# A change to a kernel

A Trainium2 kernel in raw Bass. Each change is traced through the code before it is run; then its result is given, and at the end why.

## The inputs

From the reference program:

~~~python
D_MODEL = 1024
BATCH = 1
SEQ = 256
DEPTH = 4
N_MIXERS = 3
HEAD_DIM = 64
RMS_EPS = 1e-6
NSA_HEADS = 16
NSA_GROUPS = 4
NSA_REP = NSA_HEADS // NSA_GROUPS
NSA_KV = NSA_GROUPS * HEAD_DIM
CMP_BLOCK = 32
CMP_STRIDE = 16
CMP_HIDDEN = 256
SLC_BLOCK = 64
SLC_TOPK = 16
WINDOW = 512
WIN_QBLOCK = 128
NSA_Q_CHUNK = 64
NSA_IN = NSA_HEADS * HEAD_DIM + 6 * NSA_KV + 3 * NSA_HEADS
NSA_SPLITS = [NSA_HEADS * HEAD_DIM + i * NSA_KV for i in range(7)]
MOBA_HEADS = 16
MOBA_BLOCK = 256
MOBA_TOPK = 3
MOBA_Q_CHUNK = 32
CONV_WIDTH = 3
D_FF = -(-8 * D_MODEL // (3 * 256)) * 256
DEPTH_2 = 2
MEM_LEN = 256
N_MIXERS_2 = 2
N_LAYERS_A = (DEPTH_2 + 1) // 2
N_LAYERS_B = DEPTH_2 // 2
MEM_HEADS = 4
MEM_HEAD_DIM = 128
MEM_W = MEM_HEADS * MEM_HEAD_DIM
CHUNK = 128
A_WIDTH = D_MODEL
A_GROUPS = 8
A_GROUP_DIM = A_WIDTH // A_GROUPS
MLA_HEADS = 8
Q_LORA = 512
KV_LORA = 256
NOPE_DIM = 128
ROPE_DIM = 64
V_DIM = 128
QK_DIM = NOPE_DIM + ROPE_DIM
ROPE_BASE = 10000.0
Q_BLOCK = 128
def setup_inputs(seed=0):
    out = dict(first_inputs(seed))
    for name, value in second_inputs(seed + 1).items():
        if name != "x":
            out[name + "_2"] = value
    return out
def setup_inputs(seed=0):
    import zlib
    import numpy as np
    out = dict(_drawn_inputs(seed))
    spreads = {}
    factors = {'mem_norm_g_2': 3.344,
     'mem_qn_g_2': 4.887,
     'mem_kn_g_2': 3.466,
     'a_ln_b_2': 2.711,
     'b_q_norm_g_2': 3.79,
     'b_qn_g_2': 3.256,
     'b_kn_g_2': 5.362,
     'moe_b_group_2': 3.065,
     'moe_b_expert_2': 3.12}
    for name, (base, spread) in spreads.items():
        noise = np.random.default_rng([zlib.crc32(name.encode()), seed]).standard_normal(out[name].shape)
        drawn = base * np.exp(spread * noise) if base else spread * noise
        out[name] = __import__('jax').numpy.asarray(drawn.astype(out[name].dtype))
    for name, factor in factors.items():
        out[name] = (out[name] * factor).astype(out[name].dtype)
    return out
~~~

## The kernel

This version passes the check below. Parts that the changes do not touch are left out, as marked.

~~~python
import math
from contextlib import ExitStack
import concourse.bass as bass
import numpy as np
from concourse import mybir
from concourse.alu_op_type import AluOpType as ALU
F32 = mybir.dt.float32
F32R = mybir.dt.float32r
BF16 = mybir.dt.bfloat16
I32 = mybir.dt.int32
ACT = mybir.ActivationFunctionType
AX = mybir.AxisListType.X
P = 128
T = 2
S = T * P
D = 1024
KD = D // P
PIECE = 2048
# ... lines 19 to 30 left out
MLA_H, NOPE, ROPE, VD = 8, 128, 64, 128
# ... lines 32 to 40 left out
class Tally:
    def __init__(self):
        self.piece = 0
        self.fill = 0
        self.at = 0
        self.readers = [[]] * 4
        self.split = 0
        self.out_base = 0
        self.split_base = 0
        self.turn = self.act_f = self.dve_f = 0
        self.chunk = self.act_z = self.dve_z = 0
        self.chunk_free = []
        self.norm = 0
        self.heads = 0
        self.h = 0
        self.outputs = 0
        self.halves = False
# ... lines 58 to 61 left out
    def flip_reader(self, act_fill_read, dve_fill_read):
        self.turn += 1
        if self.turn % 2:
            self.act_f += 1
            return "act", [(act_fill_read, self.act_f)]
        self.dve_f += 1
        return "dve", [(dve_fill_read, self.dve_f)]
    def chunk_read(self, gelu):
        self.chunk += 1
        self.act_z += 2 if gelu else 1
        self.dve_z += 0 if gelu else 1
        self.chunk_free.append((self.act_z, self.dve_z))
def build(nc, a, out):
    ctx = ExitStack()
    with ctx:
# ... lines 77 to 90 left out
        xh = sb("xh", [P, 12, S], F32R)
        xl = sb("xl", [P, 12, S], F32R)
# ... lines 93 to 136 left out
        gT = sb("gT", [P, P])
# ... lines 138 to 141 left out
        gqr = sb("gqr", [P, ROPE])
        gkr = sb("gkr", [P, ROPE])
        mbias = sb("mbias", [P, 2, 36])
        wr = z[:, :, 2608:2608 + KD * 36].rearrange("p i (k n) -> p i k n", k=KD)
        wrhl = sb("wrhl", [P, 2, KD, 72], F32R)
        wrh, wrl = wrhl[:, :, :, 0:36], wrhl[:, :, :, 36:72]
# ... lines 148 to 219 left out
        cosb = sb("cosb", [P, T, ROPE // 2])
# ... lines 221 to 232 left out
        split_tail = sem("split_tail")
# ... lines 234 to 238 left out
        h_ready = sem("h_ready")
# ... lines 240 to 252 left out
        dve_step = sem("dve_step")
# ... lines 254 to 259 left out
        small_loaded = sem("small_loaded")
# ... lines 261 to 267 left out
        router_heads = sem("router_heads")
        router_split = sem("router_split")
        angles_ready = sem("angles_ready")
        sines_ready = sem("sines_ready")
# ... lines 272 to 342 left out
            return x[:, 0:8, :].rearrange("p a b -> p (a b)")
        def over(ap, shape, *at):
            for k in at:
                ap = ap.unsqueeze(k)
            return ap.broadcast_to(shape)
        def walk(e):
            e["setup"]()
            for i in range(4):
                j = i // 3
                h_src = lambda t, k: h[:, t, k * P:(k + 1) * P]
# ... lines 353 to 357 left out
                if i % 3 == 0:
# ... lines 359 to 367 left out
                    e["gemm_in"](w_in, 0, KD, [(1536, 358)], zdst, at={2: lambda: e["nsa_gelu"](j)})
                    e["nsa_queries"](j)
# ... lines 370 to 376 stand in the diff
                    e["gemm_in"](a["moba_w_in"][0], 0, KD, [(2048, 512)], zdst)
                    e["moba_flips"](1)
                    e["moba"](a["moba_w_in"][0], (2560, 512), zdst)
                    e["prep"](lambda t, k: o_src(t, 6 + k), 2, None, "o", first=6)
                    e["gemm_out"](a["moba_w_out"][0], KD, begun=True)
                else:
# ... lines 383 to 386 left out
                    e["gemm_in"](a["conv_w_in"][0], 0, KD, [(512, 512)], zdst, between=lambda: e["conv"](0))
                    e["gemm_out"](a["conv_w_out"][0], KD, first=8, between=lambda: e["conv"](1))
                e["prep"](h_src, KD, G_FFN + 8 * i, "h")
                e["stats"](lambda t: h[:, t, :], D)
                e["glu"](11, lambda u, w, k0: a[("ffn_w_gate", "ffn_w_up")[w]][i, k0 * P:(k0 + 4) * P, bass.ds(u * FF, FF)]
# ... lines 392 to 398 stand in the diff
            e["stats"](lambda t: h[:, t, :], D)
            e["final_norm"]()
            e["gemm_in"](a["w_mem_kv_2"], 0, KD, [(0, 512)], lambda t, c, w: z[:, t, 1536 + c:1536 + c + w], back=2)
            e["gemm_in"](a["w_mem_kv_2"], 0, KD, [(512, 512)], lambda t, c, w: mv[:, t, c - 512:c - 512 + w], back=2,
                         between=lambda: e["norm_memory_keys"]())
            for i in range(2):
                e["prep"](h_src, KD, G_N1 + 8 * i, "h")
                e["stats"](lambda t: h[:, t, :], D)
                if i == 0:
# ... lines 408 to 410 left out
                    e["gemm_in"](a["a_w_in_2"][0], 0, KD, [(2048, 512)], zdst, between=lambda: e["gmlp_values"]())
                    e["gemm_in"](a["a_w_in_2"][0], 0, KD, [(0, 512)], zdst, gelu=True, between=lambda: e["gmlp_queries"]())
# ... lines 413 to 533 left out
        def flips_of_pairs(src, col, dst, n, first=0):
# ... lines 535 to 580 left out
        def plan_in(w, k0, K, chunks, dst, gelu=False, back=1, defer=False, between=None, pick=None, at={}):
# ... lines 582 to 592 left out
        nothing = lambda *x, **y: None
# ... lines 594 to 596 left out
        walk(plan | dict(gemm_in=plan_in, gemm_out=lambda w, K, **_: width_of.extend([PIECE] * (K // 2)),
                         glu=lambda units, *x, **_: width_of.extend([PIECE] * (3 * units)),
# ... lines 599 to 607 left out
        def _(sp):
            c = Tally()
            def load(n, dsts, srcs):
                wait(sp, tail_made, raw_last[n] + 1)
                for dst, src in zip(dsts, srcs):
                    sp.dma_start(dst, src).then_inc(piece_loaded[raw_slot[n]], 16)
            def gemm_in(w, k0, K, chunks, dst, gelu=False, back=1, defer=False, between=None, pick=None, at={}):
                kp = min(K, 4)
                m = kp // 2
                for c0, width in chunks:
                    for k in range(0, K, kp):
                        slot = raw_at(c.piece)[:, 0:kp * width].rearrange("p (k n) -> p k n", k=kp)
                        if pick:
                            slot = slot.rearrange("p k (n x) -> p k n x", x=P)
                            src = pick(w)[:, k:k + kp]
                        else:
                            src = w.rearrange("(k p) n -> p k n", p=P)[:, k:k + kp, c0:c0 + width]
                        load(c.piece, [slot[:, 0:m], slot[:, m:kp]], [src[:, 0:m], src[:, m:kp]])
                        c.piece += 1
            def gemm_out(w, K, first=0, between=None, begun=False):
                for k in range(0, K, 2):
                    slot = raw_at(c.piece).rearrange("p (k n) -> p k n", k=2)
                    load(c.piece, [slot[:, i, :] for i in range(2)],
# ... lines 631 to 637 stand in the diff
                        sp.dma_start(to[:, :, w, :], up(u, w, k0).rearrange("(k p) n -> p k n", p=P))\
                            .then_inc(piece_loaded[slot], 16)
                def down_piece(u, slot):
                    to = raw[:, slot, :].rearrange("p (k n) -> p k n", k=2)
                    for j in range(2):
                        sp.dma_start(to[:, j, :], down(u, j)).then_inc(piece_loaded[slot], 16)
                n = c.piece
                for i in range(2):
                    sp.wait_ge(tail_made, n + i - RING + 1)
                    gate_up_piece(0, 4 * i, (n + i) % RING)
                if loaded:
                    loaded()
                n += 2
                with sp.Fori(1, units) as u:
                    m = 3 * u + (n - 3)
                    sp.wait_ge(tail_made, m - RING + 1)
                    gate_up_piece(u, 0, n % RING)
                    sp.wait_ge(tail_made, m - RING + 2)
                    gate_up_piece(u, 4, (n + 1) % RING)
                    sp.wait_ge(tail_made, m - RING + 3)
                    down_piece(u - 1, (n + 2) % RING)
                n += 3 * (units - 1)
                sp.wait_ge(tail_made, n - RING + 1)
                down_piece(units - 1, n % RING)
                c.piece = n + 1
                c.h += 4
# ... lines 664 to 679 left out
            def late_setup():
                g = rows[:, 0, :]
                for at, src, n in ((G_FFN, a["norm_ffn"], 32), (G_N1, a["norm1_g_2"], 16),
                                   (G_N2, a["norm2_g_2"], 16), (G_CQ, a["b_q_norm_g_2"], 4),
                                   (G_CQ + 4, a["b_kv_norm_g_2"], 2)):
                    sp.dma_start(g[at:at + n, :], src.rearrange("l (k p) -> (l k) p", p=P)).then_inc(rows_loaded, 16)
                for at, src, n in ((G_MQ, a["mem_qn_g_2"], 2), (G_MK, a["mem_kn_g_2"], 2),
                                   (G_BQ, a["b_qn_g_2"][:, 0:NOPE], 1), (G_BK, a["b_kn_g_2"][:, 0:NOPE], 1),
                                   (G_BS, a["a_b_s_2"][0], 8)):
                    sp.dma_start(g[at:at + n, :], src).then_inc(rows_loaded, 16)
# ... lines 690 to 692 left out
                for at, src in ((R_POSK, a["nsa_cmp_pos_k"]), (R_POSV, a["nsa_cmp_pos_v"])):
                    sp.dma_start(g[at:at + 32, :], src.rearrange("l (j i) d -> (l j) (i d)", i=2)).then_inc(rows_loaded, 16)
            def final_norm():
                c.h += 2
            def load_memory():
# ... lines 698 to 701 left out
                for dst, src in ((final_gain, a["norm_final"].rearrange("(o n) -> o n", o=1)),
                                 (ln_gain, a["a_ln_g_2"]), (ln_bias, a["a_ln_b_2"])):
                    sp.dma_start(dst, src.broadcast_to([P, D])).then_inc(wide_loaded, 16)
# ... lines 705 to 733 left out
            wait(sp, h_ready, c.h)
# ... lines 735 to 737 left out
        def _(pe):
# ... lines 739 to 750 left out
            def four(blocks, m, free):
                for s, v in c.readers[c.at]:
                    pe.wait_ge(s, v)
                for q, b in enumerate(blocks):
                    ins = nc.tensor.transpose(bank[4 + c.at][0:m, q * P:(q + 1) * P], b, ident[:, :])
                ins.then_inc(fill_ready, 1)
                c.readers[c.at] = free
                c.fill += 1
                c.at = (c.at + 1) % 4
            def prep(src, K, gain, source, first=0):
# ... lines 761 to 766 left out
                    pe.wait_ge(dve_z_read, c.dve_z)
                elif source == "o":
                    pe.wait_ge(o_ready, c.job)
                if not first:
                    c.split_base = c.split
                    c.at = 0
                for f in range(K // 2):
                    if source == "h":
                        pe.wait_ge(h_ready, c.h - (2 if f < 2 and c.halves else 0))
                    c.split += 1
                    four([src(t, k) for k in (2 * f, 2 * f + 1) for t in range(T)], P, [(split_tail, c.split)])
            def stats(src, width):
                c.norm += 1
            def three(y, x0, x1, cols, start, stop):
                nc.tensor.matmul(y, x0, cols(head), start=start, stop=False)
                nc.tensor.matmul(y, x0, cols(tail), start=False, stop=False)
# ... lines 783 to 788 left out
            def chunk_piece(k0, K, k, width, rows=range(4), at={}):
                kp = min(K, 4)
                pair = 2 * (c.chunk % 2)
                pe.wait_ge(tail_made, c.piece + 1)
                s = c.piece % RING
                for kk in rows[0:kp]:
                    if k + kk in at:
                        at[k + kk]()
                    x = k0 + k + kk
                    if x % 2 == 0:
                        pe.wait_ge(split_tail, c.split_base + x // 2 + 1)
                    x = x % 12
                    for t in range(T):
                        ins = three(bank[pair + t][:, 0:width], xh[:, x, t * P:(t + 1) * P],
                                    xl[:, x, t * P:(t + 1) * P],
                                    lambda r: r[:, s, kk * width:(kk + 1) * width],
                                    k + kk == 0, k + kk == K - 1)
                if kk == kp - 1:
                    ins.then_inc(piece_used, 1)
                    c.piece += 1
            def gemm_in(w, k0, K, chunks, dst, gelu=False, back=1, defer=False, between=None, pick=None, at={}):
                for c0, width in chunks:
                    chunk_bank_free()
                    for k in range(0, K, min(K, 4)):
                        chunk_piece(k0, K, k, width, at=at)
                        if between and not k:
                            between()
                    c.chunk_read(gelu)
            def early_tiles(f, b, ready):
                for s, v in ready:
                    pe.wait_ge(s, v)
                if f == 0:
                    c.split_base = c.split
                for q, (k, t) in enumerate([(k, t) for k in (2 * f, 2 * f + 1) for t in range(T)]):
                    ins = nc.tensor.transpose(bank[b][:, q * P:(q + 1) * P], o[:, t, k * P:(k + 1) * P], ident[:, :])
                ins.then_inc(fill_ready, 1)
                c.fill += 1
                c.split += 1
            def out_half(k, t):
                pe.wait_ge(split_tail, c.split_base + (3 if k == 0 else k // 2 + 1))
                pe.wait_ge(tail_made, c.piece + 1)
                s = c.piece % RING
                for kk in range(2):
                    for hf in range(2):
                        ins = three(bank[2 * t + hf][:, :], xh[:, k + kk, t * P:(t + 1) * P], xl[:, k + kk, t * P:(t + 1) * P],
                                    lambda r: r[:, s, kk * 1024 + hf * 512:kk * 1024 + hf * 512 + 512], k + kk == 0, False)
# ... lines 835 to 843 left out
            def gemm_out(w, K, first=0, between=None, begun=False):
# ... lines 845 to 848 left out
                for k in range(4 if begun else 0, K, 2):
                    pe.wait_ge(split_tail, c.split_base + k // 2 + 1)
# ... lines 851 to 857 left out
                    elif between and not k:
                        late = (c.chunk - 1) % 2
                        order = [(kk, t, hf) for t in (1 - late, late) for kk in range(2) for hf in range(2)]
                    for i, (kk, t, hf) in enumerate(order):
# ... lines 862 to 864 left out
                        x = (first + k + kk) % 12
                        ins = three(bank[2 * t + hf][:, :], xh[:, x, t * P:(t + 1) * P],
                                    xl[:, x, t * P:(t + 1) * P],
                                    lambda r: r[:, s, kk * 1024 + hf * 512:kk * 1024 + hf * 512 + 512],
                                    k + kk == 0, k + kk == K - 1)
                        if final and kk == 1 and i < 7:
                            ins.then_inc(output_ready, 1)
                    ins.then_inc(piece_used, 1)
                    c.piece += 1
                    if between and not k:
# ... lines 875 to 881 stand in the diff
                        for t in range(T):
                            ins = three(bank[first + t][:, :], xh[:, k0 + kk, t * P:(t + 1) * P],
                                        xl[:, k0 + kk, t * P:(t + 1) * P],
                                        lambda r: r[:, slot, kk * 512:(kk + 1) * 512], k0 + kk == 0, k0 + kk == KD - 1)
                    ins.then_inc(piece_used, 1)
# ... lines 887 to 893 left out
                def down_piece(slot, first, final):
# ... lines 895 to 897 left out
                    for i, (j, t, hf) in enumerate(order):
# ... lines 899 to 906 left out
                                               stop=final and j == 1, skip_group_check=True)
                        if final and j == 1 and i < 7:
                            ins.then_inc(output_ready, 1)
                    ins.then_inc(piece_used, 1)
                for i in range(2):
                    pe.wait_ge(split_tail, c.split_base + 2 * i + 2)
                    pe.wait_ge(tail_made, c.piece + 1)
                    gate_up_piece(4 * i, c.piece % RING, 2)
                    c.piece += 1
                base = c.piece
                def unit(u, first):
# ... lines 918 to 1174 left out
            def moe(i):
                v0, c0 = c.unit, c.piece
                y0 = 8 * i
                def logits():
                    pe.wait_ge(router_split, 1)
                    for k in range(KD):
                        pe.wait_ge(split_tail, c.split_base + k // 2 + 1)
                        nc.tensor.matmul(bank[0][0:72, 0:S], wrhl[:, i, k, :], xh[:, k, :], start=(k == 0), stop=False)
                        ins = nc.tensor.matmul(bank[0][0:72, 0:S], wrhl[:, i, k, :], xl[:, k, :], start=False, stop=(k == KD - 1))
                    ins.then_inc(router_sums, 1)
                def scores():
                    pe.wait_ge(router_copied, i + 1)
# ... lines 1187 to 1353 left out
            walk(dict(setup=setup, late_setup=late_setup, last_setup=nothing, prep=prep, stats=stats, gemm_in=gemm_in, gemm_out=gemm_out, glu=glu,
                      load_memory=nothing, norm_memory_keys=norm_memory_keys, memory_keys=memory_keys, nsa_blocks=nsa_blocks,
# ... lines 1356 to 1362 left out
        def _(act):
            c = Tally()
            def make_head(n, width):
                act.wait_ge(piece_loaded[raw_slot[n]], 32 * raw_turn[n])
                wait(act, piece_used, n - RING + 1)
                nc.scalar.activation(head[:, n % RING, 0:width], raw_at(n)[:, 0:width], ACT.Copy).then_inc(head_made, 1)
# ... lines 1369 to 1380 left out
            def setup():
# ... lines 1382 to 1387 left out
                nc.scalar.activation(gT[:, 0:EARLY], bank[0][:, 0:EARLY], ACT.Copy).then_inc(gains_ready, 1)
                act.wait_ge(gains_ready, 1)
            def late_setup():
# ... lines 1391 to 1397 stand in the diff
                nc.scalar.activation(sinb[:, :, :], ang[:, 0, :, :], ACT.Sin)
                nc.scalar.activation(cosb[:, :, :], ang[:, 0, :, :], ACT.Sin, scale=0.5).then_inc(sines_ready, 1)
            def prep(src, K, gain, source, first=0):
                if not first:
                    c.at = 0
                if first == 12:
                    act.wait_ge(piece_used, c.piece)
                for f in range(first // 2 % 6, first // 2 % 6 + K // 2):
                    b = bank[4 + c.at]
                    act.wait_ge(fill_ready, c.fill + 1)
                    if gain is None:
                        ins = nc.scalar.activation(xh[:, 2 * f:2 * f + 2, :], b[:, :].rearrange("p (k s) -> p k s", k=2),
                                                   ACT.Copy)
                    else:
                        for i in range(2):
                            g = gain + (2 * f - first) % 12 + i
                            ins = nc.scalar.activation(xh[:, 2 * f + i, :], b[:, i * S:(i + 1) * S], ACT.Copy,
                                                       scale=gT[:, g:g + 1])
                    ins.then_inc(split_head, 1)
                    c.fill += 1
                    c.at = (c.at + 1) % 4
                    c.split += 1
# ... lines 1420 to 1422 left out
            def stats(src, width):
                wait(act, h_ready, c.h)
                for t in range(T):
                    n = T * c.norm + t
                    wait(act, squares, n - 1)
                    nc.scalar.activation(junk[:, t, 0:width], src(t), ACT.Square, accum_out=ss[:, n:n + 1]).then_inc(squares, 1)
                c.norm += 1
            def chunk_out(norm, chunk, dst, gelu):
# ... lines 1431 to 1434 left out
                for t in range(T if gelu else 1):
                    r = T * norm + t
                    y = dst(t, c0, width)
                    nc.scalar.activation(y, as_dst(bank[pair + t][:, 0:width], y), ACT.Gelu if gelu else ACT.Copy, scale=rstd[:, r:r + 1]).then_inc(act_z_read, 1)
# ... lines 1439 to 1454 left out
            def early_heads(f, b):
                def run():
                    act.wait_ge(fill_ready, c.fill + 1)
                    nc.scalar.activation(xh[:, 2 * f:2 * f + 2, :], bank[b][:, :].rearrange("p (k s) -> p k s", k=2), ACT.Copy)\
                        .then_inc(split_head, 1)
                    c.fill += 1
                    c.split += 1
                return run
            def gemm_out(w, K, first=0, between=None, begun=False):
                for k in range(2 if begun else 0, K, 2):
                    step()
                    if between and k == (2 if begun else 0):
                        between()
# ... lines 1468 to 1474 stand in the diff
                    for t in range(T):
                        nc.scalar.activation(sil[:, t, :], bank[first + t][:, 0:FF], ACT.Silu,
                                             scale=rstd[:, r + t:r + t + 1]).then_inc(silu_done, 1)
                def gated_heads(v):
                    for t in range(T):
                        act.wait_ge(gatedT, 2 * v + (t + 1))
                        nc.scalar.activation(ah[:, :, t * P:(t + 1) * P],
                                             bank[6 + t][:, 0:2 * P].rearrange("p (j s) -> p j s", j=2),
                                             ACT.Copy).then_inc(gated_head, 1)
                def head_of(u, m):
                    act.wait_ge(piece_loaded[m % RING], 32 * u + 32 * (m // RING + 1))
                    act.wait_ge(piece_used, 3 * u + (m - RING + 1))
# ... lines 1487 to 1492 stand in the diff
                base = c.piece
                def unit(u, more):
                    m = base - 3
                    head_of(u, m + 2)
                    gated_heads(u + (v0 - 1))
                    head_of(u, m + 3)
                    act.wait_ge(piece_used, 3 * u + (m + 2))
                    silu(u)
                    if more:
                        head_of(u, m + 4)
                with act.Fori(1, units - 1) as u:
                    unit(u, True)
                unit(units - 1, base + 3 * (units - 1) + 1 < len(width_of))
                c.piece = base + 3 * (units - 1)
                gated_heads(v0 + units - 1)
                step()
                c.unit += units
                c.h += 4
# ... lines 1511 to 1521 left out
            def attend(part, jobs, beside={}):
                units = units_of(jobs)
                for i in range(len(units) + 3):
# ... lines 1525 to 1539 left out
                    if 2 <= i < len(units) + 2:
# ... lines 1541 to 1543 left out
                        nc.scalar.activation(probsT_of(u)[:, 0:w], bank[4 + u % 2][:, 0:w], ACT.Copy).then_inc(probT_copied, 1)
# ... lines 1545 to 1560 left out
            def nsa_compress(j):
# ... lines 1562 to 1564 left out
                nc.scalar.activation(position_row, bank[7][HD:HD + 1, :], ACT.Copy).then_inc(position_copied, 1)
# ... lines 1566 to 1706 left out
            def moe(i):
# ... lines 1708 to 1720 left out
                def gated_heads(n):
# ... lines 1722 to 1725 left out
                    else:
                        b = spot(n, 0)
                        nc.scalar.activation(ah[:, :, b * P:(b + 1) * P],
                                             bank[6 + b][:, 0:2 * P].rearrange("p (j s) -> p j s", j=2),
                                             ACT.Copy).then_inc(gated_head, 1)
                def y_heads(s):
                    last = last_of(s)
                    act.wait_ge(piece_used, c0 + 3 * last + 5 if last < N_EXPERT - 1 else c0 + 3 * N_EXPERT)
                    for hf in range(2):
                        nc.scalar.activation(rows_of(row_h, xh, s)[:, hf * 512:(hf + 1) * 512],
                                             bank[2 * (s % 2) + hf][:, :], ACT.Copy).then_inc(y_head, 1)
                act.wait_ge(router_sums, i + 1)
                nc.scalar.activation(lgT[0:72, :], bank[0][0:72, 0:S], ACT.Copy).then_inc(router_copied, 1)
# ... lines 1739 to 1791 left out
            walk(dict(setup=setup, late_setup=late_setup, last_setup=last_setup, prep=prep, stats=stats, gemm_in=gemm_in, gemm_out=gemm_out, glu=glu,
                      load_memory=nothing, norm_memory_keys=norm_memory_keys, memory_keys=memory_keys, nsa_blocks=nsa_blocks,
# ... lines 1794 to 1800 left out
        def _(dve):
# ... lines 1802 to 1806 left out
            def link(ins):
                count(ins)
                dve.wait_ge(dve_step, steps[0])
            def make_tail(n, width):
                dve.wait_ge(head_made, n + 1)
                s = n % RING
                nc.vector.tensor_tensor(tail[:, s, 0:width], raw_at(n)[:, 0:width], head[:, s, 0:width].bitcast(F32),
                                        ALU.subtract).then_inc(tail_made, 1)
# ... lines 1815 to 1822 left out
                c.owed -= 1
            def setup():
# ... lines 1825 to 1834 stand in the diff
                link(nc.vector.scalar_tensor_tensor(qkg[:, 2:3], gT[:, G_BQ:G_BQ + 1], float(QK) ** -0.5,
                                                    gT[:, G_BK:G_BK + 1], ALU.mult, ALU.mult))
                link(nc.vector.tensor_scalar(gqr[:, :], gqr[:, :], float(QK) ** -0.5 * float(HD) ** 0.5, None, ALU.mult))
                dve.wait_ge(consts_made, 2)
                posf = r1[:, 0, :]
                link(nc.vector.tensor_copy(posf, posi[:, :]))
                for t in range(T):
                    link(nc.vector.tensor_scalar(ang[:, 0, t, :], freq[:, :], r1[:, 0, t:t + 1], None, ALU.mult))
                magic = 1.5 * 2.0 ** 23
                link(nc.vector.tensor_scalar(ang[:, 1, :, :], ang[:, 0, :, :], 1.0 / (2 * math.pi), magic, ALU.mult, ALU.add))
                link(nc.vector.tensor_scalar(ang[:, 1, :, :], ang[:, 1, :, :], magic, None, ALU.subtract))
                part1 = 6.28125
                part2 = math.floor((2 * math.pi - part1) * 2 ** 22) / 2 ** 22
                part3 = 2 * math.pi - part1 - part2
                for part in (part1, part2, part3):
                    link(nc.vector.scalar_tensor_tensor(ang[:, 0, :, :], ang[:, 1, :, :], -part, ang[:, 0, :, :],
# ... lines 1851 to 1859 stand in the diff
                for f in range(first // 2 % 6, first // 2 % 6 + K // 2):
                    b = bank[4 + c.at]
                    dve.wait_ge(split_head, c.split + 1)
                    if gain is None:
                        ins = nc.vector.tensor_tensor(xl[:, 2 * f:2 * f + 2, :], b[:, :].rearrange("p (k s) -> p k s", k=2),
                                                      xh[:, 2 * f:2 * f + 2, :].bitcast(F32), ALU.subtract)
                    else:
                        for i in range(2):
                            g = gain + (2 * f - first) % 12 + i
                            ins = nc.vector.scalar_tensor_tensor(xl[:, 2 * f + i, :], b[:, i * S:(i + 1) * S],
                                                                 gT[:, g:g + 1], xh[:, 2 * f + i, :].bitcast(F32),
                                                                 ALU.mult, ALU.subtract)
                    ins.then_inc(split_tail, 1)
                    c.fill += 1
                    c.at = (c.at + 1) % 4
                    c.split += 1
# ... lines 1876 to 1878 left out
            def stats(src, width):
                n = T * c.norm
                dve.wait_ge(squares, n + T)
                nc.vector.tensor_scalar(var[:, n:n + T], ss[:, n:n + T], 1.0 / width, EPS, ALU.mult, ALU.add)\
# ... lines 1883 to 1910 left out
            def add_residual():
                for hf in range(2):
                    for t in range(T):
# ... lines 1914 to 1919 left out
                        nc.vector.tensor_tensor(x, x, bank[2 * t + hf][:, :], ALU.add).then_inc(h_ready, 1)
                c.h += 4
            def early_tails(f, b):
                def run():
                    dve.wait_ge(split_head, c.split + 1)
                    nc.vector.tensor_tensor(xl[:, 2 * f:2 * f + 2, :], bank[b][:, :].rearrange("p (k s) -> p k s", k=2),
                                            xh[:, 2 * f:2 * f + 2, :].bitcast(F32), ALU.subtract).then_inc(split_tail, 1)
                    c.fill += 1
                    c.split += 1
                return run
            def gemm_out(w, K, first=0, between=None, begun=False):
                for k in range(2 if begun else 0, K, 2):
                    step()
# ... lines 1933 to 1939 stand in the diff
                    for t in range(T):
                        k = rstd[:, r + t:r + t + 1]
                        dve.wait_ge(silu_done, 2 * u + (2 * v0 + t + 1))
                        nc.vector.scalar_tensor_tensor(actb[:, t, :], bank[first + t][:, FF:2 * FF], k, sil[:, t, :],
                                                       ALU.mult, ALU.mult).then_inc(gated, 1)
                def gated_tails(v):
                    for t in range(T):
                        dve.wait_ge(gated_head, 2 * v + (t + 1))
                        x = ah[:, :, t * P:(t + 1) * P].bitcast(F32)
                        nc.vector.tensor_tensor(al[:, :, t * P:(t + 1) * P],
                                                bank[6 + t][:, 0:2 * P].rearrange("p (j s) -> p j s", j=2), x,
                                                ALU.subtract).then_inc(gated_tail, 1)
                def tail_of(u, m):
                    dve.wait_ge(head_made, 3 * u + (m + 1))
                    s = m % RING
# ... lines 1955 to 1961 stand in the diff
                    m = base - 3
                    tail_of(u, m + 2)
                    gated_tails(u + (v0 - 1))
                    tail_of(u, m + 3)
                    gate_unit(u)
                    if more:
                        tail_of(u, m + 4)
                with dve.Fori(1, units - 1) as u:
                    unit(u, True)
                unit(units - 1, base + 3 * (units - 1) + 1 < len(width_of))
                c.piece = base + 3 * (units - 1)
                gated_tails(v0 + units - 1)
                step()
                c.unit += units
                add_residual()
# ... lines 1977 to 2081 left out
            def nsa(j, w, chunk, dst):
# ... lines 2083 to 2118 left out
                def output(m):
                    def run():
# ... lines 2121 to 2124 left out
                        nc.vector.tensor_tensor(x, x, bank[2 + m % 2][:, :], ALU.add).then_inc(cmp_out_copied, 1)
# ... lines 2126 to 2152 left out
            def conv_taps(half):
# ... lines 2154 to 2156 left out
                four = range(4 * half, 4 * half + 4)
# ... lines 2158 to 2166 left out
            def conv(half):
# ... lines 2168 to 2173 left out
                for f in range(2 * half, 2 * half + 2):
                    y = kT[:, 8 + 2 * f:10 + 2 * f, :]
                    x = (2 * f + 8) % 12
                    dve.wait_ge(split_head, c.split + 1)
                    nc.vector.tensor_tensor(xl[:, x:x + 2, :], y, xh[:, x:x + 2, :].bitcast(F32),
                                            ALU.subtract).then_inc(split_tail, 1)
                    c.split += 1
            def final_norm():
                dve.wait_ge(rstd_ready, c.norm)
                dve.wait_ge(wide_loaded, 48)
                for t in range(T):
                    n = T * (c.norm - 1) + t
                    nc.vector.scalar_tensor_tensor(h[:, t, :], h[:, t, :], rstd[:, n:n + 1], final_gain,
                                                   ALU.mult, ALU.mult).then_inc(h_ready, 1)
                c.h += 2
            def gmlp_norms():
# ... lines 2190 to 2196 left out
                nc.vector.tensor_scalar(lnr[:, :], mvar[:, :, 1], EPS, None, ALU.add).then_inc(ln_var, 1)
# ... lines 2198 to 2293 left out
            def moe(i):
# ... lines 2295 to 2303 left out
                def row_tail(t):
                    dve.wait_ge(row_heads, T * i + t + 1)
                    nc.vector.tensor_tensor(row_l[:, t, :, :], h[:, t, :].rearrange("q (p k) -> q k p", k=KD),
                                            row_h[:, t, :, :].bitcast(F32), ALU.subtract).then_inc(row_tails, 1)
# ... lines 2308 to 2415 left out
                def weigh_slots():
# ... lines 2417 to 2422 left out
                    nc.vector.tensor_tensor(cw[:, 1, :, :], cw[:, 1, :, :], cw[:, 0, :, :], ALU.subtract).then_inc(weights_ready, 1)
                def slot_tail(k):
                    dve.wait_ge(slot_heads, KD * i + k + 1)
                    nc.vector.scalar_tensor_tensor(slot_xl[:, k, :], bank[7][:, :], gN2[:, i, k:k + 1],
                                                   slot_xh[:, k, :].bitcast(F32), ALU.mult, ALU.subtract).then_inc(slot_tails, 1)
# ... lines 2428 to 2434 left out
                def gated_tails(n):
                    dve.wait_ge(gated_head, 2 * v0 + jobs_before(n + 1))
                    if n < WHOLE:
                        nc.vector.tensor_tensor(al[:, :, :], bank[6][:, :].rearrange("p (j s) -> p j s", j=2),
                                                ah[:, :, :].bitcast(F32), ALU.subtract).then_inc(gated_tail, 2)
                    else:
                        b = spot(n, 0)
                        x = ah[:, :, b * P:(b + 1) * P].bitcast(F32)
                        nc.vector.tensor_tensor(al[:, :, b * P:(b + 1) * P],
                                                bank[6 + b][:, 0:2 * P].rearrange("p (j s) -> p j s", j=2), x,
                                                ALU.subtract).then_inc(gated_tail, 1)
# ... lines 2446 to 2451 left out
                def y_tails(s):
                    for hf in range(2):
                        dve.wait_ge(y_head, 8 * i + 2 * s + hf + 1)
                        at = slice(hf * 512, (hf + 1) * 512)
                        nc.vector.tensor_tensor(rows_of(row_l, xl, s)[:, at], bank[2 * (s % 2) + hf][:, :],
                                                rows_of(row_h, xh, s)[:, at].bitcast(F32), ALU.subtract).then_inc(y_tail, 1)
# ... lines 2458 to 2506 left out
                for hf in range(2):
                    for t in range(T):
# ... lines 2509 to 2511 left out
                        nc.vector.tensor_tensor(x, x, acc(t, hf)[:, :], ALU.add).then_inc(h_ready, 1)
                c.h += 4
            walk(dict(setup=setup, late_setup=late_setup, last_setup=last_setup, prep=prep, stats=stats, gemm_in=gemm_in, gemm_out=gemm_out, glu=glu,
                      load_memory=nothing, norm_memory_keys=norm_memory_keys, memory_keys=memory_keys, nsa_blocks=nsa_blocks,
# ... lines 2516 to 2522 left out
        def _(pool):
            c = Tally()
            steps = [0]
            def link(ins):
                steps[0] += 1
                ins.then_inc(pool_step, 1)
                pool.wait_ge(pool_step, steps[0])
            def setup():
# ... lines 2531 to 2534 left out
                for i in range(2):
                    pool.dma_start(wr[:, i, :, 0:N_GROUP], a["moe_w_group_2"][i].rearrange("(k p) n -> p k n", p=P))\
                        .then_inc(small_loaded, 16)
                    pool.dma_start(wr[:, i, :, N_GROUP:36], a["moe_w_expert_2"][i].rearrange("(k p) n -> p k n", p=P))\
                        .then_inc(small_loaded, 16)
                    pool.dma_start(mbias[:, i, 0:N_GROUP], a["moe_b_group_2"][i:i + 1, :].broadcast_to([P, N_GROUP]))\
                        .then_inc(small_loaded, 16)
                    pool.dma_start(mbias[:, i, N_GROUP:36], a["moe_b_expert_2"][i:i + 1, :].broadcast_to([P, N_EXPERT]))\
                        .then_inc(small_loaded, 16)
                pool.dma_start(gN2[:, :, :], a["norm2_g_2"].rearrange("i (p k) -> p i k", k=KD)).then_inc(small_loaded, 16)
                pool.dma_start(gqr[:, :], a["b_qn_g_2"][0:1, NOPE:QK].broadcast_to([P, ROPE])).then_inc(small_loaded, 16)
                pool.dma_start(gkr[:, :], a["b_kn_g_2"][0:1, NOPE:QK].broadcast_to([P, ROPE])).then_inc(small_loaded, 16)
                for t in range(T):
                    pool.dma_start(posi[:, t:t + 1], a["positions_2"][0, t * P:(t + 1) * P].rearrange("(p o) -> p o", o=1))\
                        .then_inc(small_loaded, 16)
# ... lines 2550 to 2657 left out
            def moe(i):
                pool.wait_ge(h_ready, c.h)
# ... lines 2660 to 2686 left out
~~~

## The check

Each version is built for the chip and then run in the instruction-level simulator with its race detector on. The run must end, and the outputs must be finite and agree with the reference within bounds. A version can fail by a data race, a semaphore race, a deadlock, NaN or inf, wrong values, a read of memory that it has not written, or a refusal by the build. The simulator fills memory that was never written with NaN and refuses most reads of bytes that still belong to an earlier tile. The race detector takes semaphore waits and drains, with what follows from them, as order. Queue order serves between TensorE's matmuls and transposes, except in the row-tile case below; on another engine it does not order a compute instruction's write after an earlier compute instruction's read, whatever the distance. It also counts as data races, when nothing orders them, two engines on one PSUM bank and 32-partition quadrant, reads included; two matmuls from different row tiles of one tiling mode into one bank and quadrant; and two Pool instructions in which different Q7 cores both read or both write the same 16 partitions, the cores being counted from each operand's start partition. A wait on an engine's compute instruction covers its earlier compute instructions. Most reads of SBUF or PSUM bytes last written under another tensor's name are refused, padding included.

## Change 1, to the kernel above

~~~diff
--- before.py
+++ after.py
@@ -370,7 +370,7 @@
                     e["gemm_in"](w_in, 0, KD, [(2252, 356)], zdst, at={2: lambda: e["nsa_hidden"](j), 4: lambda: e["nsa_keys_values"](j)})
                     e["nsa"](j, w_in, (1894, 358), zdst)
                     e["prep"](lambda t, k: o_src(t, 6 + k), 2, None, "o", first=6)
-                    e["gemm_out"](a["nsa_w_out"][j], KD, begun=True, between=e["last_setup"] if i == 0 else None)
+                    e["gemm_out"](a["nsa_w_out"][j], KD, begun=True)
                 elif i == 1:
                     e["gemm_in"](a["moba_w_in"][0], 0, KD, [(512 * c, 512) for c in range(4)], zdst)
                     e["moba_flips"](0)
@@ -392,7 +392,7 @@
                          if not isinstance(u, int) else
                          a[("ffn_w_gate", "ffn_w_up")[w]][i, k0 * P:(k0 + 4) * P, u * FF:(u + 1) * FF],
                          lambda u, j: a["ffn_w_down"][i].rearrange("(u j p) n -> u j p n", j=2, p=P)[u, j],
-                         **({"loaded": e["load_memory"]} if i == 3 else {}))
+                         **({"loaded": e["load_memory"]} if i == 3 else {"between": e["last_setup"]} if i == 0 else {}))
             mem_src = lambda t, k: mem[:, t, k * P:(k + 1) * P]
             e["prep"](mem_src, KD, G_MEM, "mem")
             e["stats"](lambda t: mem[:, t, :], D)
@@ -631,7 +631,7 @@
                          [w[(k + i) * P:(k + i + 1) * P, :] for i in range(2)])
                     c.piece += 1
                 c.h += 4
-            def glu(units, up, down, loaded=None):
+            def glu(units, up, down, loaded=None, between=nothing):
                 def gate_up_piece(u, k0, slot):
                     to = raw[:, slot, :].rearrange("p (k g n) -> p k g n", k=4, g=2)
                     for w in range(2):
@@ -875,7 +875,7 @@
                         between()
                 c.h += 4
                 c.halves = True
-            def glu(units, up, down, loaded=None):
+            def glu(units, up, down, loaded=None, between=nothing):
                 v0 = c.unit
                 def gate_up_piece(k0, slot, first=4):
                     for kk in range(4):
@@ -1391,7 +1391,7 @@
                 act.wait_ge(gains_banked, 2)
                 nc.scalar.activation(gT[:, EARLY:124], bank[7][:, EARLY:124], ACT.Copy)
                 nc.scalar.activation(rT[:, 0:88], bank[7][:, 128:216], ACT.Copy).then_inc(gains_ready, 1)
-            def last_setup():
+            def last_setup(n):
                 act.wait_ge(small_loaded, 16 * 13)
                 nc.scalar.activation(wrh, wr[:, :, :, :], ACT.Copy).then_inc(router_heads, 1)
                 act.wait_ge(angles_ready, 1)
@@ -1468,7 +1468,7 @@
                 c.h += 4
             def final_norm():
                 c.h += 2
-            def glu(units, up, down, loaded=None):
+            def glu(units, up, down, loaded=None, between=nothing):
                 v0 = c.unit
                 r = T * (c.norm - 1)
                 def silu(u, first=4):
@@ -1487,6 +1487,7 @@
                     nc.scalar.activation(head[:, m % RING, :], raw[:, m % RING, :], ACT.Copy).then_inc(head_made, 1)
                 step()
                 step()
+                between(1)
                 act.wait_ge(rstd_ready, c.norm)
                 act.wait_ge(piece_used, c.piece)
                 silu(0, 2)
@@ -1825,10 +1826,15 @@
                 dve.wait_ge(gains_ready, 1)
             def late_setup():
                 dve.wait_ge(gains_ready, 2)
-            def last_setup():
-                dve.wait_ge(router_heads, 1)
-                nc.vector.tensor_tensor(wrl, wr[:, :, :, :], wrh.bitcast(F32), ALU.subtract)\
-                    .then_inc(router_split, 1)
+            def last_setup(n):
+                if n:
+                    dve.wait_ge(sines_ready, 1)
+                    link(nc.vector.tensor_tensor(cosb[:, :, :], cosb[:, :, :], cosb[:, :, :], ALU.mult))
+                    link(nc.vector.tensor_scalar(cosb[:, :, :], cosb[:, :, :], -2.0, 1.0, ALU.mult, ALU.add))
+                    dve.wait_ge(router_heads, 1)
+                    nc.vector.tensor_tensor(wrl, wr[:, :, :, :], wrh.bitcast(F32), ALU.subtract)\
+                        .then_inc(router_split, 1)
+                    return
                 for i in range(2):
                     link(nc.vector.scalar_tensor_tensor(qkg[:, i:i + 1], gT[:, G_MQ + i:G_MQ + i + 1], float(MEM_D) ** -0.5,
                                                         gT[:, G_MK + i:G_MK + i + 1], ALU.mult, ALU.mult))
@@ -1851,9 +1857,6 @@
                                                         ALU.mult, ALU.add))
                 nc.vector.tensor_scalar(ang[:, 0, :, :], ang[:, 0, :, :], 3.1415925, -3.1415925, ALU.min, ALU.max)\
                     .then_inc(angles_ready, 1)
-                dve.wait_ge(sines_ready, 1)
-                link(nc.vector.tensor_tensor(cosb[:, :, :], cosb[:, :, :], cosb[:, :, :], ALU.mult))
-                link(nc.vector.tensor_scalar(cosb[:, :, :], cosb[:, :, :], -2.0, 1.0, ALU.mult, ALU.add))
             def prep(src, K, gain, source, first=0):
                 if not first:
                     c.at = 0
@@ -1933,7 +1936,7 @@
                     if between and k == (2 if begun else 0):
                         between()
                 add_residual()
-            def glu(units, up, down, loaded=None):
+            def glu(units, up, down, loaded=None, between=nothing):
                 v0 = c.unit
                 r = T * (c.norm - 1)
                 def gate_unit(u, first=4):
@@ -1955,7 +1958,9 @@
                     nc.vector.tensor_tensor(tail[:, s, :], raw[:, s, :], head[:, s, :].bitcast(F32), ALU.subtract)\
                         .then_inc(tail_made, 1)
                 step()
+                between(0)
                 step()
+                between(1)
                 gate_unit(0, 2)
                 base = c.piece
                 def unit(u, more):
~~~

### Trace

1. The diff, in its order.
- `walk`, layer 0: the `gemm_out` of `nsa_w_out` loses `between=e["last_setup"]`.
- `walk`: `glu` gets `between=e["last_setup"]` for i == 0 only.
- SP and PE `glu`: a new keyword, default `nothing`, not called in the printed parts.
- ACT `last_setup(n)`: gains an argument. Its body touches `wr`, `wrh`, `ang`, `sinb`, `cosb`, `small_loaded`, `router_heads`, `angles_ready` and `sines_ready`.
- ACT `glu`: the keyword, and `between(1)` after two `step()` calls.
- DVE `last_setup(n)`: for n = 1 it does the `cosb` finish (wait `sines_ready`) and then `wrl` (wait `router_heads`). For n = 0 it does `qkg`, `gqr`, `posi`, `r1` and `ang`, and increments `angles_ready`.
- DVE: the `cosb` lines leave the end of the old body.
- DVE `glu`: step, `between(0)`, step, `between(1)`, then `gate_unit(0, 2)`.

2. Calls and arity. `last_setup` is now called with one argument. `nothing = lambda *x, **y: None` takes any. The planning `glu` takes `**_`. For i = 1, 2 the dict is empty, and ACT and DVE call the default `nothing`. For i == 3 it is `loaded`. The Pool's `glu` entry is in left-out lines, so its signature cannot be checked. `gemm_out` guards with `if between and ...`, so its None default is safe.

3. Can the new handshake lock? ACT: `step()`, `step()`, then wait `small_loaded` >= 208, `wrh` with `router_heads` to 1, wait `angles_ready` >= 1, two Sins with `sines_ready` to 1. DVE: first `step()` needs the head of piece n, which ACT makes before it blocks. `between(0)` waits `consts_made` >= 2 and raises `angles_ready` to 1. The second `step()` needs the head of piece n+1, also already issued by ACT. `between(1)` needs `sines_ready` 1 and `router_heads` 1. Each wait points to work earlier on the other queue. PE waits `tail_made` for both pieces, and neither tail waits on PE work that comes after it beyond the ring rule already there. No cycle is found.

4. Is `wr` still intact in its new place? `wr` is `z[:, :, 2608:2896]`. Layer 0's NSA width is 16*64 + 6*256 + 48 = 2608, so its columns stop at 2608. Layer 1 (MoBA) writes `(2560, 512)`, up to 3072, which covers `wr`. The new read sits in layer 0's `glu`, ahead of that. DVE's own `wrl` read is also ahead of its layer 1 chunk work. ACT's later `z` writes need PE results that follow the residual, whose `h_ready` increments DVE issues after `wrl`. DVE's `add_residual` increments are engine instructions after that read. This closes.

5. The cosine finish. ACT writes `cosb` with `scale=0.5` and increments `sines_ready` on that instruction. DVE waits `sines_ready` >= 1, squares under `link`, then computes -2x + 1 under `link`. That gives 1 - 2 sin²(a/2), the same formula as before. Between the clamp of `ang` and this, DVE makes one tail in `tail`, and nothing printed there writes `ang`. Where `ang` and `r1` are allocated is left out, so an alias with a buffer of `glu` cannot be judged.

6. The waits that went with the moved block. Before, DVE's body opened with `dve.wait_ge(router_heads, 1)`. That increment is on ACT's `wrh` copy, which stands after `act.wait_ge(small_loaded, 16 * 13)`. Count the Pool's DMAs on `small_loaded`: 2 * 4 = 8 for weights and biases, 1 for `gN2`, 1 for `gqr`, 1 for `gkr`, 2 for `posi`. That is 13, or 208. So `router_heads` >= 1 told DVE that `gqr` and `posi` had landed. Does the n = 0 branch still have such an order?

7. The n = 0 branch goes straight to `qkg[:, i:i + 1]` from `gT`. `gT` is covered by `gains_ready` >= 2 in `late_setup`. Next comes `link(nc.vector.tensor_scalar(gqr[:, :], gqr[:, :], ...))`, which reads and rewrites the DMA's destination. Then come `dve.wait_ge(consts_made, 2)` and `tensor_copy(posf, posi[:, :])`. The `gqr` access stands even before the `consts_made` wait. The `router_heads` wait is now only in the n = 1 branch.

8. Could another path order it? DVE's last handshake with ACT before `between(0)` is `head_made` for the piece of its first `step()` in `glu`. ACT makes that head before `between(1)`, hence before its `small_loaded` wait. No other printed wait on `small_loaded` precedes this. `squares` and `split_head` carry only ACT work from before it. A wait on a Pool compute instruction would not cover a DMA: the Trainium skill, on DMA, says the ordering available is the completion semaphore at its full count. Left-out Pool or DVE lines could hold a further wait on `small_loaded`, but none is printed, and the passing code's own wait was in the ACT body.

9. Effect in time. The DMAs are issued in Pool's setup and the read comes after all of layer 0's mixer, so the bytes will probably have landed. Values and NaN checks would then be fine. The race detector goes by waits, though, and sees SWDGE writes of `gqr` and `posi` with no order against DVE's accesses.

10. The rest. `wrl` in n = 1 has its wait, and PE's `router_split` >= 1 comes in `moe`, far later. `gkr` and `mbias` readers come after n = 1, so DVE inherits the order through `router_heads`. Each increment of `angles_ready`, `sines_ready` and `router_heads` still happens once. No operand or shape is new.

11. Weighing. Handshake, `z` reuse and arithmetic close. The split of the DVE body left `gqr` and `posi` without the order that `router_heads` gave. The first access affected is the `gqr` scaling in `between(0)`, on every schedule. The forecast is a data race between the Pool-issued DMA and DVE, unless a left-out line waits on `small_loaded`.

Verdict before the run: it fails with a data race (chance of passing: 19 in 100).

### Result

The version failed with a data race.

~~~text
RaceCondition: Single-core race (core 0)
READ(gqr) without proper synchronization with prior op WRITE(gqr) that updates small_loaded to 160, but this READ only waited on small_loaded >= 0. The prior op is SDMA packets on SWDGE queue 0 (qPoolDynamic) engines 0,1,2,3,4,5,6,7,8,9,10,11,12,13,14,15 (#9 on engine 0).
Prior Instruction I-18869 :  PL DMACopy out=[dt.float32@gqr_set:[[64, 128], [1, 64]]] in=[dt.float32@in_b_qn_g_2_dram_set+128:[[0, 128], [1, 64]]] queue=qPoolDynamic mode=Copy oob_is_err=True cce_op=AluOpType.bypass single_packet=False ant_dge_precooked=False  update:S[small_loaded]+=16
Current Instruction I-15983 : DVE TensorScalarPtr wait:S[dve_step]>=96 out=[dt.float32@gqr_set:[[64, 128], [1, 64]]] in=[dt.float32@gqr_set:[[64, 128], [1, 64]], 0.5773502691896257] op0=AluOpType.mult reverse0=False op1=AluOpType.bypass reverse1=False apply_transpose=False is_tensor_scalar_addr=False is_scalar_tensor_tensor=False is_tensor_tensor_scan=False negate_second_output=False  update:S[dve_step]++1
~~~

## Trying a fix

Steps 6 and 7 found it. The message's write of `gqr` raises `small_loaded` to 160, the tenth of the 13 DMAs; DVE's scaling (I-15983) waited on `small_loaded` >= 0. One wait for 208 before `gqr` orders that access and `posi` too.

~~~diff
--- before.py
+++ after.py
@@ -1841,4 +1841,5 @@
                 link(nc.vector.scalar_tensor_tensor(qkg[:, 2:3], gT[:, G_BQ:G_BQ + 1], float(QK) ** -0.5,
                                                     gT[:, G_BK:G_BK + 1], ALU.mult, ALU.mult))
+                dve.wait_ge(small_loaded, 16 * 13)
                 link(nc.vector.tensor_scalar(gqr[:, :], gqr[:, :], float(QK) ** -0.5 * float(HD) ** 0.5, None, ALU.mult))
                 dve.wait_ge(consts_made, 2)
~~~

The count 16 * 13 is the one ACT already waits for, so DVE's `gqr` and `posi` accesses follow all the small DMAs. They are issued in the Pool's setup, so no new cycle is seen. Left-out allocations remain the risk: `ang`, `r1` or `cosb` may share bytes with a buffer live in layer 0's `glu`, and a second fault could show there. Chance of passing: 85 in 100.

The patched version passed the check.

The pass confirms that the wait on 208 orders DVE's `gqr` and `posi` accesses; the patched version was not run on a chip. It cures the fault and keeps the split. The `gqr` scaling now also awaits the later `gkr` and `posi` loads; the head of the n = 0 branch would serve too. The forecast lists `cosb` under left-out allocations, but `cosb = sb("cosb", [P, T, ROPE // 2])` is printed: a tensor of its own.

## Why change 1 failed

The Trainium skill's page on DMA gives the rule: only the full completion count says that the data has landed. Before the change, `dve.wait_ge(router_heads, 1)` at the head of DVE's `last_setup` carried that count over from ACT. On a chip without the wait, the row could be scaled before its bytes arrive, and the late bytes would land over it unscaled; the long gap makes that unlikely (not run).

The trace in hindsight. The forecast was right, for the true cause. Steps 6 to 8 decided it, and they hold. Step 2 left the Pool's `glu` signature open; the failing version was built and reached the race detector, so no argument error stopped it. Step 5 left a possible alias of `ang` or `r1` open, and step 3 leans on the left-out body of `step`; the patched version passed with the split body in place, so neither brought a fault that the check finds. Step 8's doubt about an unseen wait is settled for `gqr` by the message. Step 9 extends the fault to `posi`, which the message does not name; the patch covers it, and no run tested it alone.

To carry over. When a block is split and its opening wait goes with one half, list every access, a DMA's included, that the wait ordered, directly or through another engine, and check that the other half still has an order for each buffer it touches.
